# A change to a kernel

A Trainium2 kernel in Tile for eight cores. Each change is traced through the code before it is run; then its result is given, and at the end why.

## The inputs

From the reference program:

~~~python
D_MODEL = 1024
BATCH = 1
SEQ = 1024
DEPTH = 2
MEM_LEN = 256
BRANCH_WIDTH = D_MODEL // 2
N_BRANCH = 3
DA_QK_DIM = 64
DA_V_DIM = 2 * DA_QK_DIM
DA_WIDTH = BRANCH_WIDTH
DA_HEADS = DA_WIDTH // DA_V_DIM
DA_QK_WIDTH = 2 * DA_HEADS * DA_QK_DIM
RW_HEAD = 64
RW_WIDTH = BRANCH_WIDTH
RW_HEADS = RW_WIDTH // RW_HEAD
RW_DECAY_LORA = 64
RW_AAA_LORA = 64
RW_SHIFT_WIDTH = 3 * RW_WIDTH + RW_DECAY_LORA + RW_AAA_LORA
MU_SPLITS = (RW_WIDTH, 2 * RW_WIDTH, 3 * RW_WIDTH, 3 * RW_WIDTH + RW_DECAY_LORA)
CA_HEADS = 4
CA_WIDTH = BRANCH_WIDTH
CA_HEAD_DIM = CA_WIDTH // CA_HEADS
ROPE_THETA = 500000.0
ROPE_FRAC = 4
Q_BLOCK = 128
NORM_EPS = 1e-6
GN_EPS = 64e-5
IN_SIZES = (
    DA_QK_WIDTH, DA_QK_WIDTH, DA_WIDTH, DA_WIDTH,
    RW_WIDTH, RW_WIDTH, RW_WIDTH, RW_DECAY_LORA, RW_AAA_LORA,
    RW_WIDTH,
    CA_WIDTH, CA_WIDTH,
    N_BRANCH * D_MODEL,
)
IN_WIDTH = sum(IN_SIZES)
IN_SPLITS = tuple(sum(IN_SIZES[:i + 1]) for i in range(len(IN_SIZES) - 1))
def setup_float32(seed: int = 0) -> dict:
    key = jax.random.key(0)
    ks = jax.random.split(key, 24)
    L = DEPTH
    n = lambda k, shape, s: s * jax.random.normal(k, shape, jnp.float32)
    return {
        'x': n(ks[0], (BATCH, SEQ, D_MODEL), 1.0),
        'mem': n(ks[1], (BATCH, MEM_LEN, D_MODEL), 1.0),
        'norm_g': 1.0 + n(ks[2], (L, D_MODEL), 0.05),
        'mem_norm_g': 1.0 + n(ks[3], (L, D_MODEL), 0.05),
        'w_in': n(ks[4], (L, D_MODEL, IN_WIDTH), D_MODEL ** -0.5),
        'w_mem_kv': n(ks[5], (L, D_MODEL, 2 * CA_WIDTH), D_MODEL ** -0.5),
        'da_q_norm': 1.0 + n(ks[6], (L, DA_QK_DIM), 0.05),
        'da_k_norm': 1.0 + n(ks[7], (L, DA_QK_DIM), 0.05),
        'da_lambda': n(ks[8], (L, 4, DA_QK_DIM), 0.1),
        'da_subln': 1.0 + n(ks[9], (L, DA_V_DIM), 0.05),
        'rw_mu': jax.random.uniform(ks[10], (L, RW_SHIFT_WIDTH), jnp.float32),
        'rw_w0': -3.0 + n(ks[11], (L, RW_WIDTH), 1.0),
        'rw_w_up': n(ks[12], (L, RW_DECAY_LORA, RW_WIDTH), 0.1),
        'rw_a0': n(ks[13], (L, RW_WIDTH), 0.1),
        'rw_a_up': n(ks[14], (L, RW_AAA_LORA, RW_WIDTH), RW_AAA_LORA ** -0.5),
        'rw_k_k': 0.85 + n(ks[15], (L, RW_WIDTH), 0.05),
        'rw_k_a': 1.0 + n(ks[16], (L, RW_WIDTH), 0.05),
        'rw_r_k': n(ks[17], (L, RW_HEADS, RW_HEAD), 0.1),
        'rw_ln_g': 1.0 + n(ks[18], (L, RW_WIDTH), 0.05),
        'rw_ln_b': n(ks[19], (L, RW_WIDTH), 0.02),
        'ca_q_norm': 1.0 + n(ks[20], (L, CA_HEAD_DIM), 0.05),
        'ca_k_norm': 1.0 + n(ks[21], (L, CA_HEAD_DIM), 0.05),
        'w_branch': n(ks[22], (L, N_BRANCH, BRANCH_WIDTH, D_MODEL), BRANCH_WIDTH ** -0.5),
        'w_out': n(ks[23], (L, D_MODEL, D_MODEL), D_MODEL ** -0.5),
    }
def setup_float32(seed=0):
    import zlib
    import numpy as np
    out = dict(_drawn_inputs(seed))
    spreads = {}
    factors = {'mem_norm_g': 8.0,
     'da_q_norm': 3.146,
     'da_k_norm': 3.028,
     'da_lambda': 3.619,
     'da_subln': 3.262,
     'rw_a0': 3.156,
     'rw_k_k': 3.698,
     'rw_ln_b': 6.058,
     'ca_q_norm': 8.0,
     'ca_k_norm': 8.0}
    for name, (base, spread) in spreads.items():
        noise = np.random.default_rng([zlib.crc32(name.encode()), seed]).standard_normal(out[name].shape)
        drawn = base * np.exp(spread * noise) if base else spread * noise
        out[name] = __import__('jax').numpy.asarray(drawn.astype(out[name].dtype))
    for name, factor in factors.items():
        out[name] = (out[name] * factor).astype(out[name].dtype)
    return out
def setup_inputs():
    return {k: jnp.asarray(v).astype(jnp.bfloat16) for k, v in setup_float32(0).items()}
~~~

## The kernel

This version passes the check below. Parts that the changes do not touch are left out, as marked.

~~~python
import contextlib
import math
import ml_dtypes
import numpy as np
from concourse import bass, mybir
from concourse.libnrt import PhysicalAddress, get_dma_mask_from_physical, logical_to_physical_core_id
BF = mybir.dt.bfloat16
F16 = mybir.dt.float16
F32 = mybir.dt.float32
I32 = mybir.dt.int32
F32R = mybir.dt.float32r
AF = mybir.ActivationFunctionType
OP = mybir.AluOpType
AX = mybir.AxisListType
PSUM = bass.MemoryType.PSUM
DBG = [None]
ALL = ("core_a", "core_b", "hbm")
GROUPS = [list(range(8))]
NT = 8
NCH = 5
PSB = (2, 2, 2, 1, 1)
C = 64
LDC = -0.5 * math.exp(-0.5)
EPS = 1e-6
GN_EPS = 64e-5
# ... lines 26 to 42 left out
    def put(name, a):
        nonlocal off
        a = np.asarray(a, np.float32)
        assert a.shape[0] == 128
        cols[name] = (off, a.shape[1])
        parts.append(a)
        off += a.shape[1]
# ... lines 50 to 85 left out
LOCAL = (
# ... lines 87 to 89 left out
class Planner:
    LAT = {"PE": 0.2, "Activation": 0.1, "DVE": 0.13, "Pool": 0.15, "SP": 0.1}
    CHAIN = ("PE", "Activation", "DVE", "Pool")
    TICK, ENTRY = 3.413, 3060.0
    PACE, BULK, DEFER, CAP, HOLD = 1.0, 200, (), 0, ("local_lane",)
    def __init__(self, nc, tc):
        self.nc, self.tc = nc, tc
        self.slots = {}
        self.marks = []
    def pool(self, p, bufs):
        planner = self
        class Pool:
            def tile(self, shape, dt, name=None, tag=None, **kw):
                if tag is not None:
                    kw["tag"] = tag
                t = p.tile(shape, dt, name=name, **kw)
                planner.slots[t[:].tensor.name] = ((id(p), tag or name), kw.get("bufs", bufs))
                return t
        return Pool()
    def mark(self, name, l):
        self.marks.append((len(self.nc.cur_bb.bb.instructions), (name, l)))
# ... lines 111 to 130 left out
    def _cost(self, kind, eng, outs, ins):
        c, cols = self._base(kind, eng, outs, ins)
        if eng in ("DVE", "Activation") and outs:
            c += 0.063 * sum(1 for x in ins if x[5] == 1 and outs[0][5] > 1)
        return c, cols
# ... lines 136 to 155 left out
    def shape(self, ops, level):
        return level
    def run(self, psum, first, start=None):
        nc, tc = self.nc, self.tc
        self.psum = psum
        L = [i for i in nc.cur_bb.bb.instructions][first:]
        ops = []
        hist = {}
        manual = self.manual
        remote = None
        lastw = {}
# ... lines 167 to 169 left out
        for pos, i in enumerate(L, first):
# ... lines 171 to 204 left out
            if kind.startswith("InstRemote"):
                if remote is not None:
                    deps.setdefault(remote, False)
                remote = k
            if i.name in manual:
                deps[byname[manual[i.name]]] = True
            byname[i.name] = k
            cost, cols = (0.05, 0) if eng == "SP" or kind.startswith("InstRemote") or "DMA" in kind else self._cost(kind, eng, outs, ins)
# ... lines 213 to 229 left out
        def lag(a, b):
            if a["size"]:
                return a["size"] + 1.6
            if a["eng"] == b["eng"] and a["eng"] == "PE":
                return 0.0
            return self.LAT[a["eng"]]
# ... lines 236 to 395 left out
        for e in self.CHAIN:
            ks = order.get(e, [])
            for a, b in zip(ks, ks[1:]):
                tc.add_manual_dep(
# ... lines 400 to 404 left out
def i_out_names(i):
    return [a.bass_ap.tensor.name for a in i.outs if getattr(a, "bass_ap", None) is not None]
def kernel(tc, ins, outs):
    nc = tc.nc
    V, S, G, T = nc.vector, nc.scalar, nc.gpsimd, nc.tensor
# ... lines 410 to 416 left out
    w_in = ins["w_in"]
    plan = Planner(nc, tc)
    plan.manual, plan.last = {}, {}
    SYNC = mybir.DependencyInfo(mybir.DependencyClass.Sync, mybir.DependencyReason.DATA)
    def after(ins, name):
        tc.add_manual_dep(ins.ins, name, SYNC, reason="after the gather")
        plan.manual[ins.ins.name] = name
    with contextlib.ExitStack() as es:
        def sbuf(name, bufs):
            return plan.pool(es.enter_context(tc.sbuf_pool(name=name, bufs=bufs)), bufs)
        def psum(name, bufs):
            p = plan.pool(es.enter_context(tc.tile_pool(name=name, bufs=bufs, space=PSUM)), bufs)
            def make(dt=F32):
                t = p.tile([128, 512 if dt == F32 else 1024], dt, name=name)
                psums.add(t[:].tensor.name)
                return t
            return make
        psums = set()
        one = sbuf("one", 1)
        par = sbuf("par", 2)
        wk = sbuf("wk", 1)
# ... lines 438 to 445 left out
        ET = mybir.EngineType
# ... lines 447 to 449 left out
        cst = one.tile([128, cst_np.shape[1]], BF, name="cst")
        rope = one.tile([128, 2, NT, 8], F32, name="rope")
        x0 = one.tile([128, 1024], BF, name="x0")
        ld(out=x0[:], in_=ins["x"][0])
        lda(out=cst[:], in_=cst_d[:, :])
        def cc(name):
            o, n = cols[name]
            return cst[:, o : o + n]
        ident = cc("ident")
        ident32 = one.tile([128, 128], F32, name="ident32")
        cnt = one.tile([128, 4], F32, name="cnt")
        ident16 = one.tile([128, 128], F16, name="ident16")
        def bc8(ap2d, n=NT):
            return ap2d.unsqueeze(1).to_broadcast([ap2d.shape[0], n, ap2d.shape[1]])
        def bcl(ap2d, m):
            return ap2d.unsqueeze(2).to_broadcast([ap2d.shape[0], ap2d.shape[1], m])
        def fl(t):
            return t[:].rearrange("p a b -> p (a b)")
        def rsqrt(v, n, scale, eps, tag):
            h = sm.tile([128, n], F32, name="rs_h" + tag)
            y = sm.tile([128, n], F32, name="rs_y" + tag)
            t = sm.tile([128, n], F32, name="rs_t" + tag)
# ... lines 472 to 484 left out
        def load_params(l, ld, pid):
            q = {}
            def b(name, ap, n):
                t = par.tile([128, n], BF, name="p_" + name)
                ld(out=t[:], in_=ap.partition_broadcast(128))
                q[name] = t
            mu = par.tile([128, 2], BF, name="p_mu")
# ... lines 492 to 497 left out
            up = par.tile([128, 64], BF, name="p_up")
# ... lines 499 to 501 left out
            b0 = par.tile([128, 64], BF, name="p_b0")
# ... lines 503 to 510 left out
            qk = par.tile([128, 128], BF, name="p_qkg")
# ... lines 512 to 515 left out
            lam = par.tile([128, 4, 64], BF, name="p_lam")
# ... lines 517 to 519 left out
        def load_ng(l):
            t = par.tile([128, 1024], BF, name="p_ng")
            ld(out=t[:], in_=ins["norm_g"][l].partition_broadcast(128))
            return t
        def cs(dst, l, c0, n):
            ld(out=dst, in_=w_in[l, :, c0 if isinstance(c0, slice) else bass.ds(c0, n)].rearrange("(k p) c -> p k c", p=128))
        def load_rw_w(l):
            rw = one.tile([128, 8, 256], BF, name="w_rw")
            cs(rw[:, :, 0:128], l, slice(3584, 3712), 128)
            for i in range(2):
                cs(rw[:, :, 128 + i * 64 : 192 + i * 64], l, pid * 64 + (2048 + 512 * i), 64)
            return rw
        def load_da_w(l):
            da = one.tile([128, 8, 128], BF, name="w_da")
            cs(da[:, :, 0:64], l, pid * 64, 64)
            cs(da[:, :, 64:128], l, pid * 64 + 512, 64)
            return da
        order = []
        zoff = dict(zb=3712, za=1536, q=4224, zc=4736, va=1024, vb=3072)
        def w_chunk(l, n):
            if n in zoff:
                order.append(((l, n), w_in[l, :, zoff[n] : zoff[n] + 512], BF))
            elif n == "c" and l == 0:
                for i in range(2):
                    order.append(((l, "b", 2, i), ins["w_branch"][l, 2, 256 * i : 256 * i + 256], F32R))
            elif n in ("c", "a", "b"):
                order.append(((l, "b", "abc".index(n), 0), ins["w_branch"][l, "abc".index(n)], BF))
            else:
                order.append(((l, "g", n), w_in[l, :, 5248 + 512 * n : 5760 + 512 * n], BF))
# ... lines 549 to 561 left out
        def prefetch(upto):
            while len(loaded) < min(upto, len(order)):
                key, src, dt = order[len(loaded)]
                t = wch.tile([128, 4096 if dt == BF else 2048], dt, name="wch")
                i = (ld if dt == BF else G.dma_start)(
                    out=t[:].rearrange("p (k c) -> p k c", k=src.shape[0] // 128), in_=src.rearrange("(k p) c -> p k c", p=128)
                )
                if gate[0] is not None:
                    after(i, gate[0])
                    gate[0] = None
                loaded[key] = t
        hold = [0]
        def used(key):
            hold[0] = max(hold[0], keys.index(key) + 1 + NCH)
            prefetch(hold[0])
        def norm_and_send(x_ap, ng, l, w):
            junk = wk.tile([128, 1024], BF, name="junk", tag="dsq")
            ssq = sm.tile([128, 2], F32, name="ssq")
            for j in range(2):
                js = slice(j * 512, j * 512 + 512)
                S.activation(junk[:, js], x_ap[:, js], AF.Square, accum_out=ssq[:, j : j + 1])
            s1 = sm.tile([128, 1], F32, name="ssq1")
            V.tensor_tensor(s1[:], ssq[:, 0:1], ssq[:, 1:2], OP.add)
            rn = rsqrt(s1[:], 1, 1.0 / 1024, EPS, "1")
            h = wk.tile([128, 1024], F16, name="h", tag="cP")
            hl = one.tile([128, 8, 128], F16, name="hl")
            for j in range(2):
                js = slice(j * 512, j * 512 + 512)
                V.scalar_tensor_tensor(h[:, js], x_ap[:, js], rn[:, 0:1], ng[:, js], OP.mult, OP.mult)
                pt = ps_p(F16)
                for k in range(4):
                    T.transpose(pt[:, k * 128 : k * 128 + 128], h[:, j * 512 + k * 128 : j * 512 + k * 128 + 128], ident16[:])
                e = S.activation(hl[:, 4 * j : 4 * j + 4, :].rearrange("p a b -> p (a b)"), pt[:, 0:512], AF.Copy)
            hT = one.tile([128, 8, 1032], F16, name="hT")
            V.memset(hT[:, :, 7:8], 0.0)
            view = hT[:, :, 8:1032].rearrange("p k (r t) -> p k r t", r=8)
            with tc.collective(replica_groups=GROUPS, shared_outs=[view], sems=1) as co:
                (recv,) = co.sems
                co.remote_dma_broadcast_einops(view, hl[:], remote_sem=recv, repeat="R p k t -> S p k R t")
                co.wait_inc(recv, 16, acquire=[view])
            gate[0] = e.ins.name
            pl = ps_p()
            for k in range(8):
                T.matmul(pl[:, 0:128], w[:, k, 0:128], hl[:, k, :], start=k == 0, stop=k == 7)
            lol = one.tile([128, 128], F16, name="lol")
            S.activation(lol[:], pl[:, 0:128], AF.Copy)
            lo = one.tile([128, 1032], F16, name="lo")
            V.memset(lo[:, 7:8], 0.0)
            view = lo[:, 8:1032].rearrange("p (r t) -> p r t", r=8)
            with tc.collective(replica_groups=GROUPS, shared_outs=[view], sems=1) as co:
                (recv,) = co.sems
                co.remote_dma_broadcast_einops(view, lol[:], remote_sem=recv, repeat="R p t -> S p R t")
                co.wait_inc(recv, 16, acquire=[view])
            def low_part():
                h32 = wk.tile([128, 1024], F32, name="h32", tag="tg")
                hlo = wk.tile([128, 1024], F16, name="hlo", tag="cPT")
                V.scalar_tensor_tensor(h32[:], x_ap, rn[:, 0:1], ng[:], OP.mult, OP.mult)
                G.tensor_tensor(hlo[:], h32[:], h[:], OP.subtract)
                ll = one.tile([128, 8, 128], F16, name="ll")
                pt = ps_p(F16)
                for k in range(8):
                    T.transpose(pt[:, k * 128 : k * 128 + 128], hlo[:, k * 128 : k * 128 + 128], ident16[:])
                S.activation(fl(ll), pt[:], AF.Copy)
                return ll
            return (hT, lo), hl, low_part
        mem = {}
        def mem_load(gname):
            lg = (pid // 4)
            hd = (pid % 4)
            memt = wk.tile([128, 2, 1024], BF, name="memt", tag="xf")
            i = ld(out=memt[:], in_=ins["mem"][0].rearrange("(a p) d -> p a d", p=128))
            after(i, gname)
            g = wk.tile([128, 1024], BF, name="memg", tag="yT")
            ld(out=g[:], in_=ins["mem_norm_g"][bass.ds(lg, 1)][0].partition_broadcast(128))
            wkv = wk.tile([128, 8, 256], BF, name="wkv", tag="brA")
# ... lines 637 to 641 left out
            gq = wk.tile([128, 2, 128], BF, name="memgq")
# ... lines 643 to 645 left out
        def mem_lane():
            memt, g, wkv, gq = (mem[n] for n in ("memt", "g", "wkv", "gq"))
            ssq = sm.tile([128, 2], F32, name="mssq")
            mT = wk.tile([128, 8, 256], F16, name="mT", tag="brB")
            junk = wk.tile([128, 1024], BF, name="junk", tag="yc")
# ... lines 651 to 653 left out
            for a in range(2):
                h = wk.tile([128, 1024], F16, name="mh", tag=("cP", "cPT")[a])
                V.scalar_tensor_tensor(h[:], memt[:, a, :], rn[:, a : a + 1], g[:], OP.mult, OP.mult)
                pt = ps_p(F16)
                for j in range(8):
                    T.transpose(pt[:, j * 128 : j * 128 + 128], h[:, j * 128 : j * 128 + 128], ident16[:])
                S.activation(mT[:, :, a * 128 : a * 128 + 128], pt[:].rearrange("p (a b) -> p a b", a=8), AF.Copy)
            pk = ps_p()
            for a in range(2):
                for k in range(8):
                    T.matmul(pk[:, a * 256 : a * 256 + 256], mT[:, k, a * 128 : a * 128 + 128], wkv[:, k, :], start=k == 0, stop=k == 7)
            yield
            kv = wk.tile([128, 2, 256], F32, name="kv", tag="cqT")
            S.activation(kv[:].rearrange("p a b -> p (a b)"), pk[:], AF.Copy)
            ks = sm.tile([128, 2], F32, name="mks")
# ... lines 669 to 671 left out
            gg = wk.tile([128, 128], F32, name="gg")
            V.tensor_tensor(gg[:], gq[:, 0, :], gq[:, 1, :], OP.mult)
            kn = wk.tile([128, 2, 128], F32, name="kn", tag="cP")
            for a in range(2):
                V.scalar_tensor_tensor(kn[:, a, :], kv[:, a, 0:128], rk[:, a : a + 1], gg[:], OP.mult, OP.mult)
            snd = wk.tile([128, 512], F32R, name="memsnd", tag="yT")
# ... lines 678 to 683 left out
            allm = one.tile([128, 8, 512], F32R, name="allm")
            with tc.collective(replica_groups=GROUPS, shared_outs=[allm[:]], sems=1) as co:
                (recv,) = co.sems
                co.remote_dma_broadcast_einops(allm[:], snd[:], remote_sem=recv, repeat="R p f -> S p R f")
                co.wait_inc(recv, 16, acquire=[allm[:]])
            yield 0.3, 12.0
            flags["allm"] = allm
        flags = {}
        def rw_main(l, q, w, hT, res):
            hT, lo = hT
            f = fl
            mu32 = sm.tile([128, 2], F32, name="mu32")
            V.tensor_copy(mu32[:], q["mu"][:])
            om = sm.tile([128, 2], F32, name="om32")
            V.tensor_scalar(om[:], mu32[:], -1.0, 1.0, OP.mult, OP.add)
            lm = wk.tile([128, 1024], F16, name="lm", tag="pSa")
            V.tensor_scalar(lm[:], lo[:, 7:1031], mu32[:, 0:1], None, OP.mult)
            loT = wk.tile([128, 1024], BF, name="loT")
            V.scalar_tensor_tensor(loT[:], lo[:, 8:1032], om[:, 0:1], lm[:], OP.mult, OP.add)
            S.activation(loT[0:64, :], loT[0:64, :], AF.Tanh)
            pS = wk.tile([128, 1026], F32, name="pS", tag="pSb")
            V.memset(pS[:, 0:1], 0.0)
            rkT = wk.tile([128, 1024], BF, name="rkT")
            for hf in range(2):
                pw = ps_r()
                for k in range(8):
                    T.matmul(pw[:], w[:, k, 128:256], hT[:, k, 8 + 512 * hf : 520 + 512 * hf], start=k == 0, stop=k == 7)
                S.activation(pS[:, 1 + 512 * hf : 513 + 512 * hf], pw[:], AF.Copy, scale=mu32[:, 1:2])
                V.scalar_tensor_tensor(rkT[:, 512 * hf : 512 * hf + 512], pw[:], om[:, 1:2], pS[:, 512 * hf : 512 * hf + 512], OP.mult, OP.add)
                yield
            th = []
            for j in range(2):
# ... lines 716 to 726 left out
                t = wk.tile([128, NT, 64], F16 if j == 0 else BF, name="th%d" % j)
# ... lines 728 to 731 left out
            E = {}
# ... lines 733 to 736 left out
            rk = wk.tile([128, NT, 128], BF, name="rk")
# ... lines 738 to 742 left out
            for j, (n, pp, sc) in enumerate((("E1", pci, LDC), ("Ei", pci, -LDC), ("E0", pce, LDC))):
                E[n] = wk.tile([128, NT, 64], BF, name=n)
                S.activation(f(E[n]), pp[:], AF.Exp, scale=sc, bias=cnt[:, j : j + 1])
            yield 0.55, 0
            kk = wk.tile([128, NT, 64], BF, name="kk")
            kka = wk.tile([128, NT, 64], BF, name="kka", tag="RkT")
            k1 = wk.tile([128, NT, 64], BF, name="k1", tag="bon")
            G.tensor_tensor(kka[:], k, bc8(q["ka"][:]), OP.mult)
            G.tensor_tensor(k1[:], k, kka[:], OP.subtract)
            tmp = wk.tile([128, NT, 64], BF, name="tmp")
            V.tensor_tensor(kk[:], k, bc8(q["kk"][:]), OP.mult)
            V.tensor_tensor(tmp[:], kk[:], kk[:], OP.mult)
            s8 = sm.tile([128, NT], F32, name="s8")
# ... lines 756 to 758 left out
            cat = wk.tile([128, 4, NT, 64], BF, name="cat", tag="pSa")
            at, rt, bt, kt = (cat[:, j] for j in range(4))
            am = wk.tile([128, NT, 64], BF, name="am")
# ... lines 762 to 769 left out
            fch = wk.tile([128, NT], F32, name="fch")
# ... lines 771 to 773 left out
            ab = wk.tile([128, NT, 64], BF, name="ab", tag="k2")
            V.tensor_tensor(ab[:], am[:], kk[:], OP.mult)
            V.tensor_tensor(bt, ab[:], E["Ei"][:], OP.mult)
            xT = wk.tile([128, 4, 4, 128], BF, name="xT", tag="pSb")
            def tr2(js):
                pt = ps_r(BF)
                for d, j in enumerate(js):
                    for m in range(4):
                        T.transpose(
# ... lines 783 to 786 left out
                p4 = pt[:].rearrange("p (m d t) -> p m d t", m=4, d=2)
                if js == (0, 2):
                    V.tensor_copy(xT[:, :, 0, :], p4[:, :, 0, :])
                    S.activation(xT[:, :, 2, :], p4[:, :, 1, :], AF.Copy)
# ... lines 791 to 795 left out
            k2 = wk.tile([128, NT, 64], BF, name="k2", tag="k2b")
# ... lines 797 to 801 left out
            def chT(j, i, h):
                p = (i % 2) * 64
                return xT[p : p + 64, i // 2, j, h * 64 : h * 64 + 64]
            def chT2(i, h):
                p = (i % 2) * 64
                return xT[p : p + 64, i // 2, 0:2, h * 64 : h * 64 + 64]
            def amat(jl, jr, mname, name, tag=None):
                t = wk.tile([128, NT, 64], BF, name=name, tag=tag or name)
# ... lines 810 to 821 left out
            def amat2(jl, names):
                ts = [wk.tile([128, NT, 64], BF, name=n, tag=g) for n, g in names]
# ... lines 824 to 837 left out
            def v3(p):
                return p[:].rearrange("p (a b) -> p a b", a=NT)
            def masked(p, mname, name, tag=None):
                t = wk.tile([128, NT, 64], BF, name=name, tag=tag or name)
                V.tensor_tensor(t[:], v3(p), bc8(cc(mname)), OP.mult)
                return t
            LT = amat(2, 0, "m_su", "LT")
            D = amat(0, 2, "lv1", "D0")
            yield 1.1, 0
            DT = wk.tile([128, NT, 64], BF, name="DT0")
# ... lines 848 to 852 left out
            def plus(p, m):
                T.matmul(p[:], ident, m, start=True, stop=False, skip_group_check=True)
            def per_chunk(fn):
                for i in range(NT):
                    for h in range(2):
                        fn(i, slice(h * 64, h * 64 + 64), slice(i * 64, i * 64 + 64))
            v = res["v"]
            Z = wk.tile([128, NT, 128], BF, name="Z", tag="loT")
# ... lines 861 to 863 left out
            for s in (2, 4, 8, 16, 32):
                px = ps_r()
                per_chunk(lambda i, hs, fs: T.matmul(px[hs, fs], LT[hs, i, :], D[hs, i, :], start=True, stop=True))
                X = masked(px, "lv%d" % s, "X", "E1")
# ... lines 868 to 881 left out
                if s != 32:
# ... lines 883 to 885 left out
                    D2 = wk.tile([128, NT, 64], BF, name="D%d" % s, tag=("kk", "am")[s.bit_length() % 2])
                    V.tensor_copy(f(D2), pd[:])
                    D = D2
# ... lines 889 to 891 left out
                DT2 = wk.tile([128, NT, 64], BF, name="DT%d" % s, tag=("tmp", "th1")[s.bit_length() % 2])
# ... lines 893 to 896 left out
                DT = DT2
                yield (1.1, 0.3) if s != 32 else (0.55, 0.9)
            WU = wk.tile([128, NT, 128], BF, name="WU", tag="rkT")
# ... lines 900 to 911 left out
            PT = wk.tile([128, NT, 64], BF, name="PT", tag="Ei")
# ... lines 913 to 925 left out
            M = wk.tile([128, NT, 64], BF, name="M")
# ... lines 927 to 929 left out
            RW = wk.tile([128, NT, 64], BF, name="RW", tag="E0")
            def side():
                prw = ps_r()
                def rwm(i, hs, fs):
                    T.matmul(prw[hs, fs], WU[hs, i, 0:64], RbT[hs, i, :], start=True, stop=False)
                    T.matmul(prw[hs, fs], rt[hs, i, :], cc("id64")[hs], start=False, stop=True)
                def some(fn, i0):
                    for i in range(i0, i0 + 2):
                        for h in range(2):
                            fn(i, slice(h * 64, h * 64 + 64), slice(i * 64, i * 64 + 64))
# ... lines 940 to 944 left out
            tmp2 = wk.tile([128, NT, 64], BF, name="tmp2", tag="AkT")
            bon = wk.tile([128, NT, 64], BF, name="bon")
            G.tensor_tensor(tmp2[:], r, k2[:], OP.mult)
            G.tensor_tensor(tmp2[:], tmp2[:], bc8(q["rk"][:]), OP.mult)
            y = wk.tile([128, NT, 64], F32, name="y", tag="vT")
            ysq = wk.tile([128, NT, 64], BF, name="ysq", tag="D0")
            yb = wk.tile([128, NT, 64], BF, name="yb", tag="DT0")
            snd = wk.tile([128, NT, 64], BF, name="rwsnd", tag="LT")
            def gnorm(h0):
# ... lines 954 to 967 left out
                mean = sm.tile([128, 4], F32, name="mean")
# ... lines 969 to 975 left out
                var = sm.tile([128, 4], F32, name="var")
# ... lines 977 to 985 left out
            for c in range(1, 2 * NT - 1):
# ... lines 987 to 993 left out
                if c == 5:
                    bs = sm.tile([128, NT], F32, name="bs")
# ... lines 996 to 1010 left out
            rec = one.tile([128, NT, 64], BF, name="rwrec")
            with tc.collective(replica_groups=GROUPS, shared_outs=[rec[:]], sems=1) as co:
                (recv,) = co.sems
                co.remote_dma_broadcast_einops(rec[:], snd[:], remote_sem=recv, rearrange="R p S f -> S p R f")
                co.wait_inc(recv, 16, acquire=[rec[:]])
            res["rw"] = rec
            yield 0.5, 10.0
        def da_lane(l, q, wd, hT, res):
            hp = l == 0
            QD = F16 if hp else BF
            hT = hT[0]
            qk = wk.tile([128, NT, 2, 64], F32 if hp else BF, name="qk")
            vv = res["vv"]
            for i4 in range(2):
                pw = ps_d()
                for d in range(4):
                    i = 4 * i4 + d
                    for k in range(8):
                        T.matmul(pw[:, d * 128 : d * 128 + 128], hT[:, k, 8 + 128 * i : 136 + 128 * i], wd[:, k, :], start=k == 0, stop=k == 7)
                S.activation(qk[:, 4 * i4 : 4 * i4 + 4].rearrange("p a b c -> p (a b c)"), pw[:], AF.Copy)
            res["proj_done"] = True
            flags["dalo"] = True
            sq = wk.tile([128, 2 * NT, 64], BF, name="dsq")
            S.activation(sq[:].rearrange("p a b -> p (a b)"), qk[:].rearrange("p a b c -> p (a b c)"), AF.Square)
            ss = sm.tile([128, 2 * NT], F32, name="dss")
# ... lines 1036 to 1039 left out
            if hp:
                qn = wk.tile([128, NT, 2, 64], F16, name="qn")
# ... lines 1042 to 1044 left out
            if not hp:
                rq = sm.tile([128, NT], F32, name="drq")
                V.tensor_scalar(rq[:], rn2[:, :, 0], 0.125, None, OP.mult)
                V.tensor_tensor(qk[:, :, 1], qk[:, :, 1], bcl(rn2[:, :, 1], 64), OP.mult)
            rt = [wk.tile([128, NT, 8], F32, name="rope%d" % j) for j in range(4)]
# ... lines 1050 to 1060 left out
            qkT = wk.tile([64, 2, 1024], QD, name="qkT")
# ... lines 1062 to 1070 left out
            snd = wk.tile([128, NT, 128], BF, name="dasnd", tag="dsq")
            st = {}
            def score(i):
                n = (i + 1) * 128
                pss = []
                mx = sm.tile([128, 2], F32, name="dmx")
# ... lines 1077 to 1089 left out
                nb = sm.tile([128, 1], F32, name="dnb")
# ... lines 1091 to 1094 left out
                P = wk.tile([128, 1024], BF, name="dP", bufs=2)
                sums = sm.tile([128, 2], F32, name="dsum")
                for b, (ps_, w) in enumerate(pss):
                    S.activation(P[:, b * 512 : b * 512 + w], ps_[:, 0:w], AF.Exp, bias=nb[:], scale=0.125 if hp else rq[:, i : i + 1], accum_out=sums[:, b : b + 1])
                rs = sm.tile([128, 1], F32, name="drs", bufs=4)
# ... lines 1100 to 1104 left out
            def trans(i):
                n = (i + 1) * 128
                P = st[i][0]
# ... lines 1108 to 1110 left out
                PT = wk.tile([128, 1024], BF, name="dPT", bufs=2)
# ... lines 1112 to 1117 left out
            def pv(i):
                P, rs, PT = st.pop(i)
                po = ps_p()
                for j in range(i + 1):
                    T.matmul(po[:, 0:128], PT[:, j * 128 : j * 128 + 128], vv[:, j, 0:128], start=j == 0, stop=j == i)
                S.activation(snd[:, i, :], po[:, 0:128], AF.Copy, scale=rs[:])
                return 0.07 * (i + 1)
# ... lines 1125 to 1140 left out
            rec = one.tile([128, NT, 128], BF, name="darec")
            with tc.collective(replica_groups=GROUPS, shared_outs=[rec[:]], sems=1) as co:
                (recv,) = co.sems
                co.remote_dma_broadcast_einops(rec[:], snd[:], remote_sem=recv, rearrange="R p S f -> S p R f")
                co.wait_inc(recv, 16, acquire=[rec[:]])
            res["da"] = rec
            yield 0.3, 6.0
            res["da_here"] = True
        def chunk_w(key):
            prefetch(keys.index(key) + 1)
            return loaded[key]
        def v_lane(l, q, hl, res):
            snd = one.tile([128, 8, 192], F16, name="vsnd")
# ... lines 1154 to 1166 left out
            rec = one.tile([128, NT, 192], F16, name="vrec")
            with tc.collective(replica_groups=GROUPS, shared_outs=[rec[:]], sems=1) as co:
                (recv,) = co.sems
                co.remote_dma_broadcast_einops(rec[:], snd[:], remote_sem=recv, rearrange="R p S f -> S p R f")
                co.wait_inc(recv, 16, acquire=[rec[:]])
            res["vv"] = rec
            raw = rec[:, :, 128:192]
            om = sm.tile([128, 64], F32, name="omv")
            G.tensor_scalar(om[:], q["muv"][:], -1.0, 1.0, OP.mult, OP.add)
            vm = wk.tile([128, NT, 64], F16, name="vm", tag="tz")
            vo = wk.tile([128, NT, 64], F16, name="vo", tag="vT")
            V.tensor_tensor(vm[:], raw, bc8(q["muv"][:]), OP.mult)
            G.tensor_tensor(vo[:], raw, bc8(om[:]), OP.mult)
            pw = ps_g()
            T.matmul(pw[:], ident, fl(vo), start=True, stop=False, skip_group_check=True)
            T.matmul(pw[:], cc("shift"), fl(vm), start=False, stop=False, skip_group_check=True)
            T.matmul(pw[:, 64:512], cc("last"), fl(vm)[:, 0:448], start=False, stop=True, skip_group_check=True)
            v = res["v"] = wk.tile([128, NT, 64], BF, name="v")
            S.activation(fl(v), pw[:], AF.Copy)
            yield
        def local_lane(l, q, hl, ll, res):
            z = res["z"] = {}
            res["nl"] = lam_phase(l, q)
            tg = res["tg"] = wk.tile([128, 3072], BF, name="tg")
            for n in LOCAL[l]:
                if n == "c":
                    yield from attend_lane(l, q, res)
                    continue
                if n not in zoff:
                    w = chunk_w((l, "g", n))
                    pw = ps_g()
                    for k in range(8):
                        T.matmul(pw[:], hl[:, k, :], w[:, k * 512 : k * 512 + 512], start=k == 0, stop=k == 7)
                    used((l, "g", n))
                    S.activation(tg[:, n * 512 : n * 512 + 512], pw[:], AF.Tanh, scale=0.5)
                    continue
                w = chunk_w((l, n))
                hs = (hl, ll) if n == "q" and l == 0 else (hl,)
                pw = ps_g()
                for m, h in enumerate(hs):
                    for k in range(8):
                        T.matmul(pw[:], h[:, k, :], w[:, k * 512 : k * 512 + 512], start=k == 0 and m == 0, stop=k == 7 and m == len(hs) - 1)
                used((l, n))
                if n == "q":
                    res["qc"] = wk.tile([128, 512], F32, name="qc")
                    S.activation(res["qc"][:], pw[:], AF.Copy)
                else:
                    zd = F32 if n == "zc" and l == 0 else BF
                    t = wk.tile([128, 512], zd, name="tz")
                    S.activation(t[:], pw[:], AF.Tanh, scale=0.5)
                    z[n] = wk.tile([128, 512], zd, name="s" + n)
                    V.scalar_tensor_tensor(z[n][:], t[:], 1.0, pw[:], OP.add, OP.mult)
                if l == 0 and n == "zc":
                    res["next"] = load_da_w(1), load_rw_w(1), load_params(1, ld, pid), load_ng(1)
            res["szb"] = z["zb"]
        def attend_lane(l, q, res):
            qc, z = res["qc"], res["z"]
            allm = flags["allm"]
            szc = z["zc"]
            sq = wk.tile([128, 4, 128], BF, name="csq", tag="tz")
            S.activation(sq[:].rearrange("p a b -> p (a b)"), qc[:], AF.Square)
            ss = sm.tile([128, 4], F32, name="css")
            V.tensor_reduce(ss[:], sq[:], AX.X, OP.add)
            rq = rsqrt(ss[:], 4, 1.0 / 128, EPS, "4")
            V.tensor_scalar(rq[:], rq[:], 128.0 ** -0.5, None, OP.mult)
            pt = ps_c()
            for h in range(4):
                T.transpose(pt[:, h * 128 : h * 128 + 128], qc[:, h * 128 : h * 128 + 128], ident32[:])
            qT = wk.tile([128, 512], F32R, name="cqT")
            V.tensor_copy(qT[:], pt[:, 0:512])
            yield 0.55, 3.5
            y = wk.tile([128, 512], F32 if l == 0 else BF, name="yc")
            for h2 in range(2):
                ps_ = ps_c()
                for d in range(2):
                    h = 2 * h2 + d
                    T.matmul(ps_[:, d * 256 : d * 256 + 256], qT[:, h * 128 : h * 128 + 128], allm[:, 4 * l + h, 0:256], start=True, stop=True)
                mx = sm.tile([128, 2], F32, name="cmx")
                V.tensor_reduce(mx[:], ps_[:].rearrange("p (a b) -> p a b", a=2), AX.X, OP.max)
                nb = sm.tile([128, 2], F32, name="cnb")
                V.scalar_tensor_tensor(nb[:], mx[:], -1.0, rq[:, 2 * h2 : 2 * h2 + 2], OP.mult, OP.mult)
                P = wk.tile([128, 512], F32, name="cP")
                sums = sm.tile([128, 2], F32, name="csum")
                for d in range(2):
                    h = 2 * h2 + d
                    S.activation(P[:, d * 256 : d * 256 + 256], ps_[:, d * 256 : d * 256 + 256], AF.Exp, bias=nb[:, d : d + 1], scale=rq[:, h : h + 1], accum_out=sums[:, d : d + 1])
                rs = sm.tile([128, 2], F32, name="crs")
                V.reciprocal(rs[:], sums[:])
                V.tensor_scalar(rs[:], rs[:], 0.5, None, OP.mult)
                yield 0.35, 2.5
                pt = ps_c()
                for j in range(4):
                    T.transpose(pt[:, j * 128 : j * 128 + 128], P[:, j * 128 : j * 128 + 128], ident32[:])
                PT = wk.tile([128, 512], F32R, name="cPT")
                S.activation(PT[:], pt[:, 0:512], AF.Copy)
                yield 0.55, 0.8
                po = ps_c()
                for d in range(2):
                    h = 2 * h2 + d
                    for j in range(2):
                        T.matmul(
                            po[:, d * 128 : d * 128 + 128],
                            PT[:, d * 256 + j * 128 : d * 256 + j * 128 + 128],
                            allm[:, 4 * l + h, 256 + j * 128 : 384 + j * 128],
                            start=j == 0,
                            stop=j == 1,
                        )
                for d in range(2):
                    h = 2 * h2 + d
                    V.scalar_tensor_tensor(y[:, h * 128 : h * 128 + 128], po[:, d * 128 : d * 128 + 128], rs[:, d : d + 1], szc[:, h * 128 : h * 128 + 128], OP.mult, OP.mult)
                yield 0.5, 0
            res["acc"] = yield from branch(l, 2, y, res["tg"], None, ps_c)
        def da_out(l, q, res):
            z = res["z"]
            sza = z["za"]
            nl, fac = res["nl"]
            V.scalar_tensor_tensor(sza[:].rearrange("p (a b) -> p a b", a=4), sza[:].rearrange("p (a b) -> p a b", a=4), fac, bc8(q["sub"][:], 4), OP.mult, OP.mult)
            d4 = res["da"][:].rearrange("p (h c) f -> p h c f", c=2)
            o = wk.tile([128, 4, 128], F32, name="o", tag="qc")
            V.scalar_tensor_tensor(o[:], d4[:, :, 1, :], nl[:], d4[:, :, 0, :], OP.mult, OP.add)
            sq = wk.tile([128, 4, 128], BF, name="osq", tag="tz")
            S.activation(sq[:].rearrange("p a b -> p (a b)"), o[:].rearrange("p a b -> p (a b)"), AF.Square)
            ss = sm.tile([128, 4], F32, name="oss")
            V.tensor_reduce(ss[:], sq[:], AX.X, OP.add)
            rn = rsqrt(ss[:], 4, 1.0 / 128, EPS, "4")
            ya = wk.tile([128, 512], BF, name="ya", tag="cP")
            for h in range(4):
                V.scalar_tensor_tensor(ya[:, h * 128 : h * 128 + 128], o[:, h, :], rn[:, h : h + 1], sza[:, h * 128 : h * 128 + 128], OP.mult, OP.mult)
            yield 0, 6.0
            res["acc"] = yield from branch(l, 0, ya, res["tg"], res["acc"])
        def branch(l, n, y, tg, acc, ps=None):
            ps = ps or ps_p
            hp = l == 0 and n == 2
            yT = wk.tile([128, 512], F32R if hp else BF, name="yT")
            pt = ps(F32 if hp else BF)
            for j in range(4):
                T.transpose(pt[:, j * 128 : j * 128 + 128], y[:, j * 128 : j * 128 + 128], ident32[:] if hp else ident)
            V.tensor_copy(yT[:], pt[:, 0:512])
            yield 0.55 if hp else 0.3, 0.7
            AD = F32 if l == 0 else BF
            ws = [chunk_w((l, "b", n, i)) for i in range(2 if hp else 1)]
            wr = lambda k: ws[k // 2][:, (k % 2) * 1024 : (k % 2) * 1024 + 1024] if hp else ws[0][:, k * 1024 : k * 1024 + 1024]
            tmp = wk.tile([128, 1024], AD, name="brt", tag="brB") if acc is not None else None
            if acc is None:
                acc = wk.tile([128, 1024], AD, name="acc", tag="brA")
                first = True
            else:
                first = False
            for j in range(2):
                js = slice(j * 512, j * 512 + 512)
                pw = ps()
                for k in range(4):
                    T.matmul(pw[:], yT[:, k * 128 : k * 128 + 128], wr(k)[:, js], start=k == 0, stop=k == 3)
                    if k == 1:
                        yield 0.53, 0
                g = tg[:, n * 1024 + j * 512 : n * 1024 + j * 512 + 512]
                if first:
                    V.scalar_tensor_tensor(acc[:, js], g, 1.0, pw[:], OP.add, OP.mult)
                else:
                    V.scalar_tensor_tensor(tmp[:, js], g, 1.0, pw[:], OP.add, OP.mult)
                    V.tensor_tensor(acc[:, js], tmp[:, js], acc[:, js], OP.add)
                yield 0.53, 0
            for i in range(len(ws)):
                used((l, "b", n, i))
            return acc
        def lam_phase(l, q):
            lam_init = 0.8 - 0.6 * math.exp(-0.3 * l)
            t = sm.tile([128, 2, 64], F32, name="lt")
            l4 = q["lam"][:].rearrange("p (a b) c -> p a b c", a=2)
            V.tensor_tensor(t[:], l4[:, :, 0, :], l4[:, :, 1, :], OP.mult)
            s2 = sm.tile([128, 2], F32, name="ls")
            V.tensor_reduce(s2[:], t[:], AX.X, OP.add)
            e = sm.tile([128, 2], F32, name="le")
            S.activation(e[:], s2[:], AF.Exp)
            nl = sm.tile([128, 1], F32, name="lnl")
            V.tensor_tensor(nl[:], e[:, 1:2], e[:, 0:1], OP.subtract)
            V.tensor_scalar(nl[:], nl[:], -lam_init, None, OP.add)
            return nl, 0.5 * (1.0 - lam_init)
        def tail(l, x_ap, res, wo_extra):
            tg, acc = res["tg"], res["acc"]
            yb = wk.tile([128, 512], BF, name="ybl", tag="cPT")
            V.scalar_tensor_tensor(yb[:], res["rw"][:].rearrange("p a b -> p (a b)"), 0.5, res["szb"][:], OP.mult, OP.mult)
            if l == 0:
                dbg("ybl", yb[:])
            for _ in branch(l, 1, yb, tg, acc):
                pass
            hp = l == 0
            mT = wk.tile([128, 1024], F32R if hp else BF, name="mgT", tag="pSa")
            for j2 in range(2):
                pt = ps_r(F32 if hp else BF)
                for j in range(4):
                    T.transpose(pt[:, j * 128 : j * 128 + 128], acc[:, j2 * 512 + j * 128 : j2 * 512 + j * 128 + 128], ident32[:] if hp else ident)
                (V.tensor_copy if j2 == 0 else S.copy)(mT[:, j2 * 512 : j2 * 512 + 512], pt[:, 0:512])
            if hp:
                ws = [chunk_w((l, "o", i)) for i in range(2)]
                wr = lambda k: wo_extra[:, k * 1024 : k * 1024 + 1024] if k < 4 else ws[(k - 4) // 2][:, (k % 2) * 1024 : (k % 2) * 1024 + 1024]
            else:
                ws = [chunk_w((l, "o", i)) for i in range(2)]
                wr = lambda k: ws[k // 4][:, (k % 4) * 1024 : (k % 4) * 1024 + 1024]
            last = l == 1
            xn = one.tile([128, 1024], BF, name="xlast", tag="x0") if last else wk.tile([128, 1024], F32, name="xf")
            halves = []
            for j in range(2):
                js = slice(j * 512, j * 512 + 512)
                pw = ps_r()
                for k in range(8):
                    T.matmul(pw[:], mT[:, k * 128 : k * 128 + 128], wr(k)[:, js], start=k == 0, stop=k == 7)
                V.scalar_tensor_tensor(xn[:, js], pw[:], 0.5, x_ap[:, js], OP.mult, OP.add)
            return xn
        ng = load_ng(0)
        w_rw = load_rw_w(0)
        V.tensor_copy(ident32[:], ident)
        V.tensor_scalar(cnt[:], cc("cnt"), LDC, None, OP.mult)
        V.tensor_copy(ident16[:], ident)
        w_da = load_da_w(0)
        hT, hl, low = norm_and_send(x0[:], ng, 0, w_rw)
        ll = low()
        q = [load_params(0, ld, pid), None]
        ld(out=rope[:].rearrange("p a b c -> p (a b c)"), in_=rope_d[:, :])
        mem_load(gate[0])
        gate[0] = None
        prefetch(NCH)
        x_ap = x0
        w_da1 = w_rw1 = ng1 = None
        def run(lane):
            plan.mark(lane.__name__, l)
            for _ in lane:
                pass
        for l in range(2):
            res = {}
            run(v_lane(l, q[l], hl, res))
            if l == 0:
                run(mem_lane())
            run(da_lane(l, q[l], w_da, hT, res))
            run(rw_main(l, q[l], w_rw, hT, res))
            run(local_lane(l, q[l], hl, ll, res))
            run(da_out(l, q[l], res))
            wo_extra = None
            if l == 0:
                w_da, w_rw, q[1], ng = res["next"]
                wo_extra = one.tile([128, 4096], F32R, name="wo_extra", tag="hT")
                G.dma_start(out=wo_extra[:].rearrange("p (k c) -> p k c", k=4), in_=ins["w_out"][0, 0:512].rearrange("(k p) c -> p k c", p=128))
            plan.mark("tail", l)
            x_ap = tail(l, x_ap, res, wo_extra)
            if l == 0:
                dbg("x1", x_ap[:])
                hT, hl, _ = norm_and_send(x_ap[:], ng, 1, w_rw)
                for i in range(2):
                    used((0, "o", i))
        every = one.tile([128, 8, 1024], BF, name="every", tag="hT")
        G.memset(every[:], 0.0)
        with tc.collective(replica_groups=GROUPS, shared_outs=[every[:]], sems=2) as co:
            plan.run(psums, first)
            for arm in tc.SwitchCoreId([ET.Pool], n=128):
                rank = arm.logical % 8
                to = logical_to_physical_core_id(arm.logical - rank, arm.node_id_4, trn_type="TRN2")
                dst = PhysicalAddress.from_phys(to)
                masks = [
                    get_dma_mask_from_physical(logical_to_physical_core_id(arm.logical - rank + r, arm.node_id_4, trn_type="TRN2"), to)
                    for r in range(8)
                ]
                for j in range(2):
                    js = slice(j * 512, j * 512 + 512)
                    co.remote_dma(
                        every[:, rank, js], x_ap[:, js], remote_sem=co.sems[j], pid=dst.pnc, routing_id=dst.rid, dma_engine_mask=masks[rank]
                    )
                if rank == 0:
                    for j in range(2):
                        co.wait_inc(co.sems[j], sum(m.bit_count() for m in masks), acquire=[every[:, :, j * 512 : j * 512 + 512]])
            for j in range(2):
                js = slice(j * 512, j * 512 + 512)
                ld(out=out[0, :, js].rearrange("(r p) f -> p r f", p=128), in_=every[:, :, js])
        if DBG[0]:
            print("planned", plan.finish)
~~~

## The check

Each version is built for the chip and then run in the instruction-level simulator with its race detector on. The run must end, and the outputs must be finite and agree with the reference within bounds. A version can fail by a data race, a semaphore race, a deadlock, NaN or inf, wrong values, a read of memory that it has not written, or a refusal by the build. The simulator fills memory that was never written with NaN and refuses most reads of bytes that still belong to an earlier tile. Tile gives a tile its slot at its first write; tiles of one tag take their slots in the order in which the code first writes them, while other ready work may be reordered; a deadlock over slots is found when the kernel is built.

## Change 1, to the kernel above

~~~diff
--- before.py
+++ after.py
@@ -1370,7 +1370,10 @@
                 js = slice(j * 512, j * 512 + 512)
                 pw = ps_r()
                 for k in range(8):
-                    T.matmul(pw[:], mT[:, k * 128 : k * 128 + 128], wr(k)[:, js], start=k == 0, stop=k == 7)
+                    i = T.matmul(pw[:], mT[:, k * 128 : k * 128 + 128], wr(k)[:, js], start=k == 0, stop=k == 7)
+                    if (j, k) == (1, 0):
+                        plan.manual[i.ins.name] = prev
+                    prev = i.ins.name
                 V.scalar_tensor_tensor(xn[:, js], pw[:], 0.5, x_ap[:, js], OP.mult, OP.add)
             return xn
         ng = load_ng(0)
@@ -1413,9 +1416,8 @@
                 hT, hl, _ = norm_and_send(x_ap[:], ng, 1, w_rw)
                 for i in range(2):
                     used((0, "o", i))
-        every = one.tile([128, 8, 1024], BF, name="every", tag="hT")
-        G.memset(every[:], 0.0)
-        with tc.collective(replica_groups=GROUPS, shared_outs=[every[:]], sems=2) as co:
+        every = hT[0][:].bitcast(BF)[:, :, 8:1032]
+        with tc.collective(replica_groups=GROUPS, shared_outs=[every], sems=2) as co:
             plan.run(psums, first)
             for arm in tc.SwitchCoreId([ET.Pool], n=128):
                 rank = arm.logical % 8
~~~

### Trace

1. Hunks in diff order.
- Hunk 1, the second half of `tail`: each output matmul is bound to `i`. At `(j, k) == (1, 0)`, `plan.manual` gets an entry naming `prev`, the matmul before it. Operands, `ps_r` banks and start/stop flags stay as they were.
- Hunk 2, first part: the tile `every` of tag "hT" and its `G.memset` go. `every` becomes a view of `hT[0]`, the F16 tile [128, 8, 1032], read as BF, columns 8:1032.
- Hunk 2, second part: `shared_outs=[every]` instead of `[every[:]]`. Sems, remote DMAs, waits and stores are unchanged.

2. Is `prev` bound when it is read? For j=0, k=0 the test is false and `prev` is set. That repeats to k=7, so at j=1, k=0 `prev` names matmul (0,7). At k=1..7 the test is false. Each call of `tail` adds one entry. The comprehension's `i` in `ws` has its own scope, so nothing is shadowed.

3. Can that entry form a cycle? It is read by `deps[byname[manual[i.name]]] = True`, and `byname[i.name] = k` fills in program order, so (0,7) is recorded before (1,0) looks it up. The edge points backward in the list. Both are PE instructions, for which `lag` gives 0.0. The two `pw` tiles are first written in that order in the code as well, and evacuation of half 0 needs only half 0. The entry adds no semaphore, but none is needed: the two groups write separate `ps_r` tiles, and every `pw` read follows its own group by tile tracking. This edge closes no loop.

4. Which tile does `hT[0]` name at the end? `norm_and_send` returns `(hT, lo), hl, low_part`, and the l == 0 branch assigns it again after `tail`. At l == 1 no such call occurs, so it is layer 1's tile. Slot "hT" passes from layer 0's hT to `wo_extra` to layer 1's hT. Formerly `every` came fourth; now no later tile claims that slot, so the view is not stale.

5. Shape and legality: F16 and BF are both 2 bytes, so the bitcast keeps [128, 8, 1032] and the slice gives [128, 8, 1024]. Rows step 2064 bytes, starting at byte 16. `every[:, rank, js]` runs from row 0, elements 8..519, to row 7, elements 520..1031: inside the tile. The earlier gather already used the same columns as a `shared_outs` view. Space does not grow.

6. Who writes the bytes before the stores? On rank 0, for each j, eight senders write eight rows of 512 columns, covering all rows over j=0,1. `co.wait_inc(... acquire=[every[:, :, j * 512 : j * 512 + 512]])` precedes the load of that half. On ranks 1 to 7 nobody sends, and the store reads the old hT. Those bytes were filled by layer 1's broadcast, whose repeat gives all eight r blocks, so they are not unwritten.

7. Could ranks 1 to 7 show NaN? A BF NaN or inf needs exponent bits all ones, patterns from 0x7F80. Finite F16 patterns end at 0x7BFF, so they reinterpret as finite BF. Formerly these ranks stored zeros, which cannot match the reference either; the result is gathered on rank 0 only. Their change from zeros to other finite values does not alter rank 0's answer.

8. Removing the memset removes its wait on hT's readers. Can a peer overwrite rank 0's hT while layer 1's `da_lane` or `rw_main` still multiplies from it? Their readers are `hT[:, k, 8 + 128 * i : 136 + 128 * i]` and `hT[:, k, 8 + 512 * hf : 520 + 512 * hf]`. The new `shared_outs=[every]` names the same tile, so opening the collective is a write to bytes with recorded readers, and the tile's access history orders it behind them. `rwrec` shows that such an opening needs no local memset: layer 1's instance has none and relies on the collective as its first writer.

9. Does rank 0's data path still have counts that match? The wait value is the sum of mask bits over eight senders for each of two semaphores, unchanged. `lo` and columns 0..7 of hT stay outside the view.

10. Forecast: no fault found. The riskiest access is the peers' remote write over hT on rank 0; the line that closes it is `with tc.collective(replica_groups=GROUPS, shared_outs=[every], sems=2) as co:`, naming the tile with its readers. Some doubt stays about how a bitcast view is tracked there. The version is expected to pass.

Verdict before the run: it passes the check (chance of passing: 79 in 100).

### Result

The version passed the check.

## Why change 1 passed

A near version read memory that it had not written, or went out of bounds:

~~~text
concourse.bass_interp.WorkerFailure: Worker process crashed during simulation: 2 (exit code 1), 3 (exit code 1), 4 (exit code 1), 5 (exit code 1), 6 (exit code 1)
Worker 2 raised RuntimeError: Attempt to read data for sbuf tensor every_3572 (id: 492) accessed memory that's potentially conflicting with
- wo_extra_1902 (line 105, id: 276)
- hT_1995 (line 105, id: 291)
~~~

From that version to this one:

~~~diff
--- before.py
+++ after.py
@@ -1417,6 +1417,6 @@
                 for i in range(2):
                     used((0, "o", i))
-        every = one.tile([128, 8, 1024], BF, name="every", tag="hT")
-        with tc.collective(replica_groups=GROUPS, shared_outs=[every[:]], sems=2) as co:
+        every = hT[0][:].bitcast(BF)[:, :, 8:1032]
+        with tc.collective(replica_groups=GROUPS, shared_outs=[every], sems=2) as co:
             plan.run(psums, first)
             for arm in tc.SwitchCoreId([ET.Pool], n=128):
~~~

The weak place is the store after the switch, `in_=every[:, :, js]`, which runs on all eight cores. The destination `to` is built from `arm.logical - rank`, so only rank 0 receives the `co.remote_dma` data; on ranks 1 to 7 this collective writes nothing into `every`.

In the near version `every` is a fresh tile of tag "hT" with no memset. The message shows worker 2 refused on a read of `every_3572`, whose bytes still belonged to `wo_extra_1902` and `hT_1995`, earlier users of that slot. The listed workers are 2 to 6, and the message does not say how the others ended. `shared_outs=[every[:]]` gave those cores no written bytes.

This version differs from it only in `every = hT[0][:].bitcast(BF)[:, :, 8:1032]` and the matching `shared_outs`. The view belongs to layer 1's hT, whose columns 8 to 1031 were filled on every core by the layer 1 gather; its `co.wait_inc(recv, 16, acquire=[view])` makes the core's later reads of those bytes wait for the count. The store therefore reads the tile's own, written bytes. In the original kernel `G.memset(every[:], 0.0)` gave that protection. The deciding rule, that most reads, this store's among them, may not touch bytes still held by an earlier tile, comes from the description of the check and the message. Rank 0 is kept right because its arm's `co.wait_inc` announces each half's full count: the call itself holds no engine, but the store after the switch reads the acquired bytes and so waits for that count.

On a chip. No chip run of this version is shown, and a pass in the simulator leaves that open.

The trace in hindsight. The forecast was right. Step 6 decided it, with step 4: the store on ranks 1 to 7 reads layer 1's own hT, filled by that layer's gather. Step 6 is false in "On ranks 1 to 7 nobody sends": every arm of the switch issues two `co.remote_dma` calls, so each of the eight ranks sends, and on ranks 1 to 7 nothing is received.

Step 8's claim that opening the collective orders the peers' writes behind hT's readers rested on a guess about the builder. The passing run, with the race detector on, settles that doubt and step 10's about the bitcast view for the simulator. Step 3's ordering partly rested on left-out lines of `run`.

To carry over. When a fill of a gather buffer is removed, check on every core that receives nothing whether the later store still reads bytes written under that tile; a view of a live, fully written tile keeps them readable, a fresh tile in its slot does not.
